# A change to a kernel

A Trainium2 kernel in raw Bass. Each change is traced through the code before it is run; then its result is given, and at the end why.

## The inputs

From the reference program:

~~~python
D_MODEL = 1024
BATCH = 1
SEQ = 512
DEPTH = 2
DEC_BATCH = 1
DEC_SEQ = 32
PAST_LEN = 128
CHUNK = 64
N_EVEN = (DEPTH + 1) // 2
N_ODD = DEPTH // 2
ALPHA = (2 * DEPTH) ** 0.25
BETA = (8 * DEPTH) ** -0.25
LN_EPS = 1e-5
D_MIX = D_MODEL
GLA_HEADS = 4
GLA_DV = D_MIX // 2 // GLA_HEADS
GLA_DK = GLA_DV // 2
GLA_GATE_RANK = 16
GLA_GATE_TAU = 16.0
POOL_GROUPS = 4
POOL_WIDTH = D_MIX // 2
POOL_CH = POOL_WIDTH // POOL_GROUPS
POOL_WINDOWS = (2, 4, 8, 16)
POOL_HIST = 15
D_IN_EVEN = 2 * GLA_HEADS * GLA_DK + 2 * GLA_HEADS * GLA_DV + GLA_GATE_RANK + POOL_WIDTH
MLA_HEADS = 8
MLA_NOPE = 64
MLA_ROPE = 32
MLA_V = 64
MLA_Q_RANK = 256
MLA_KV_RANK = 128
ROPE_THETA = 10000.0
ATTN_Q_BLOCK = 128
MLA_SCALE = (MLA_NOPE + MLA_ROPE) ** -0.5
GMLP_GROUPS = 4
GMLP_WIDTH = D_MIX - MLA_HEADS * MLA_V
GMLP_CH = GMLP_WIDTH // GMLP_GROUPS
GMLP_CHUNK = 128
D_IN_ODD = MLA_Q_RANK + MLA_KV_RANK + MLA_ROPE + 2 * GMLP_WIDTH
N_GROUPS = 4
EXPERTS_PER_GROUP = 8
TOP_K = 2
~~~

The reference program's inputs, by name, type and shape:

~~~text
x_prompt: float32 [1, 512, 1024]
x_sample: float32 [1, 32, 1024]
state_gla: float32 [1, 1, 4, 64, 128]
state_pool: float32 [1, 1, 15, 512]
cache_mla_ckv: float32 [1, 1, 128, 128]
cache_mla_kpe: float32 [1, 1, 128, 32]
w_in_even: float32 [1, 1024, 2064]
w_gate_up: float32 [1, 16, 256]
b_gate: float32 [1, 256]
gla_norm_g: float32 [1, 128]
pool_w: float32 [1, 4, 128, 128]
pool_scale: float32 [1, 512]
w_out_even: float32 [1, 1024, 1024]
w_in_odd: float32 [1, 1024, 1440]
mla_q_norm_g: float32 [1, 256]
mla_w_uq: float32 [1, 256, 768]
mla_kv_norm_g: float32 [1, 128]
mla_w_uk: float32 [1, 128, 512]
mla_w_uv: float32 [1, 128, 512]
gmlp_norm_g: float32 [1, 512]
gmlp_norm_b: float32 [1, 512]
gmlp_ws: float32 [1, 4, 128, 128]
gmlp_bs: float32 [1, 4, 128]
w_out_odd: float32 [1, 1024, 1024]
ln_mix_g: float32 [2, 1024]
ln_mix_b: float32 [2, 1024]
router_group_w: float32 [2, 1024, 4]
router_group_b: float32 [2, 4]
router_expert_w: float32 [2, 1024, 32]
router_expert_b: float32 [2, 32]
expert_w1: float32 [2, 32, 1024, 256]
expert_w3: float32 [2, 32, 1024, 256]
expert_w2: float32 [2, 32, 256, 1024]
ln_ffn_g: float32 [2, 1024]
ln_ffn_b: float32 [2, 1024]
~~~

## The kernel

This version passes the check below. Parts that the changes do not touch are left out, as marked.

~~~python
import concourse.bass as bass
from concourse import mybir
from contextlib import ExitStack
import numpy as np
F32 = mybir.dt.float32
I32 = mybir.dt.int32
U32 = mybir.dt.uint32
ALU = mybir.AluOpType
ACT = mybir.ActivationFunctionType
AX = mybir.AxisListType
P = 128
DM = 1024
KT = DM // P
SEQ, DEC, PAST = 512, 32, 128
TOK = SEQ + DEC
ROWS = [128, 128, 128, 128, 32]
# ... lines 17 to 20 left out
NE, DE = 32, 256
NG, EPG = 4, 8
SLOTS = 64
OVER = 2 * TOK // SLOTS + 1
MAXB = NE + OVER
PAIRS, NPAIR = NE // 2, MAXB // 2
SLOT13, SLOT2 = 3, 4
PEELED = PAIRS - 1
# ... lines 29 to 33 left out
W13, W2 = 2 * KT * 2 * DE, 2 * 2 * DM
SBUF = 16512
MAP = {"ident": 0, "gates": 128, "x_tok": 144, "first": 5264, "second": 5264 + 4 * W13, "rest": 5264 + 4 * W13 + 2 * W2, "end": 53214}
TABLE, ROUTER, INDEX = 5744, 6312, 6640
MH, MN, MR, MV = 8, 64, 32, 64
QW, QR = MN + MR, 256
AW, MW = QR + P + MR, 512
# ... lines 41 to 46 left out
def constant_table():
# ... lines 48 to 55 left out
    valid = tok < TOK
    put(c, "valid", valid * 1.0)
    for layer, order in enumerate(ORDERS):
# ... lines 59 to 63 left out
    for w in (2, 4, 8, 16):
        inside = (i[:, None] <= i[None, :]) & (i[:, None] > i[None, :] - w)
        count = np.minimum(i[None, :] + 1, w)
        put(c, f"first{w}", inside / count - np.eye(P))
        put(c, f"window{w}", inside / w - np.eye(P))
        before = (i[:, None] - P) > (i[None, :] - w)
# ... lines 70 to 74 left out
    pos = np.concatenate([pos, np.zeros(NT * P - TOK)]).astype(np.float32)
# ... lines 76 to 84 left out
    for g in ("all", "route", "even", "rope"):
        first = at
        for name in groups[g]:
            places[name] = (at - first, c[name].shape[1])
            at += c[name].shape[1]
        places["group " + g] = (first, at - first)
    return np.ascontiguousarray(np.concatenate(list(c.values()), 1).astype(np.float32)), places
class Constants:
    def __init__(self, span, S, group, name):
        first, width = S.places["group " + group]
        self.places, self.tile = S.places, span(name, [P, width])
        self.source = S.d["constants"][:, first:first + width]
    def __call__(self, name):
        at, width = self.places[name]
        return self.tile[:, at:at + width]
class Span:
    def __init__(self, nc, prefix, first, last):
        self.nc, self.prefix, self.at, self.last = nc, prefix, first, last
    def __call__(self, name, shape, dt=F32):
        size = -(-int(np.prod(shape[1:])) // 8) * 8
        assert self.at + size <= self.last, (name, self.at, size, self.last)
        tile = self.nc.alloc_sbuf_tensor_at(self.prefix + name, shape, dt, offset=SBUF + 4 * self.at)
        self.at += size
        return tile[:]
def rest(nc, prefix, first, last=None):
    return Span(nc, prefix, MAP["rest"] + first, MAP["end"] if last is None else MAP["rest"] + last)
class Stage(ExitStack):
    def __init__(self, nc, prefix):
        super().__init__()
        self.nc, self.prefix, self.sems = nc, prefix, []
    def sem(self, name):
        self.sems.append(self.nc.alloc_semaphore(self.prefix + "s_" + name))
        return self.sems[-1]
# ... lines 118 to 125 left out
class Chain:
    def __init__(self, sem):
        self.sem, self.n = sem, 0
# ... lines 129 to 132 left out
class Part:
    def __init__(self, sync, scalar, vector, gpsimd, tensor):
        self.sync, self.scalar, self.vector, self.gpsimd, self.tensor = sync, scalar, vector, gpsimd, tensor
class Weights(Stage):
    def __init__(self, nc, S, layer):
        super().__init__(nc, f"w{layer}_")
        self.S, self.layer = S, layer
        self.in13 = [self.sem(f"in13_{j}") for j in range(SLOT13)]
        self.in2 = [self.sem(f"in2_{j}") for j in range(SLOT2)]
    def w13(self, pair, c):
        return self.S.slot13[pair % SLOT13][:, c, :].rearrange("p (i k n) -> p i k n", i=2, k=KT)
    def w2(self, pair, c):
        return self.S.slot2[pair % SLOT2][:, c, :].rearrange("p (f n) -> p f n", f=2)
    def load13(self, sp, pair, experts=None):
        for c in range(2):
            e = 2 * pair + c if experts is None else experts[c]
            for i, name in enumerate(("expert_w1", "expert_w3")):
                sp.dma_start(self.w13(pair, c)[:, i, :, :], self.S.d[name][self.layer, bass.ds(e, 1), :, :].rearrange("e (p k) n -> p (e k) n", k=KT)).then_inc(self.in13[pair % SLOT13], 16)
    def load2(self, sp, pair, experts=None):
# ... lines 152 to 157 left out
class Logits:
    def __init__(self, nc, S, W, order, banks):
        self.nc, self.S, self.W, self.order, self.banks = nc, S, W, order, banks
        prefix = f"lg{W.layer}_"
        self.first, self.width = S.places["group route"]
        self.ring = rest(nc, prefix, 0)("ring", [P, 2, KT, P])
        self.table = rest(nc, prefix, TABLE, ROUTER)("table", [P, self.width])
        small = rest(nc, prefix, ROUTER, INDEX)
        self.wr, self.bias = small("wr", [P, KT, NG + NE]), small("bias", [P, NG + NE])
        self.loaded, self.tabled, self.turned, self.copied, self.ready = (W.sem("logits_" + x) for x in ("loaded", "tabled", "turned", "copied", "ready"))
    def load(self, sp):
        layer = self.W.layer
        sp.dma_start(self.wr[:, :, 0:NG], self.S.d["router_group_w"][layer].rearrange("(k p) n -> p k n", p=P)).then_inc(self.loaded, 16)
        sp.dma_start(self.wr[:, :, NG:], self.S.d["router_expert_w"][layer].rearrange("(k p) n -> p k n", p=P)).then_inc(self.loaded, 16)
        sp.dma_start(self.bias[:, 0:NG], self.S.d["router_group_b"][layer:layer + 1, :].to_broadcast([P, NG])).then_inc(self.tabled, 16)
        sp.dma_start(self.bias[:, NG:], self.S.d["router_expert_b"][layer:layer + 1, :].to_broadcast([P, NE])).then_inc(self.tabled, 16)
    def load_table(self, sp):
        sp.dma_start(self.table[:], self.S.d["constants"][:, self.first:self.first + self.width]).then_inc(self.tabled, 16)
    def constant(self, name):
        at, width = self.S.places[name]
        return self.table[:, at:at + width]
# ... lines 179 to 200 left out
    def product(self, pe, i):
# ... lines 202 to 205 left out
        for k in range(KT):
            mm = self.nc.tensor.matmul(self.place(i, n), self.ring[:, i % 2, k, 0:n], self.wr[:, k, :], start=(k == 0), stop=(k == KT - 1))
        mm.then_inc(self.ready, 1)
def out_products(T, lower, upper, t, catT, wo, rows):
    n = ROWS[t]
    if t < 4:
        for h, bank in enumerate((lower, upper)):
# ... lines 213 to 219 left out
def residual(V, lower, upper, t, x_tok, s):
    n = ROWS[t]
    parts = [(lower[0:n, :], HALF), (upper[0:n, :], HALF)] if t < 4 else [(lower[DEC * q:DEC * (q + 1), 0:256], 256) for q in range(4)]
    for i, (y, width) in enumerate(parts):
        cols = slice(i * width, (i + 1) * width)
# ... lines 225 to 237 left out
class RowNorm:
    def __init__(self, nc, sb, sem, name, ring, small=None):
        self.nc, self.ring = nc, ring
        self.g, self.b = sb(name + "_g", [P, DM]), sb(name + "_b", [P, DM])
        sb = small or sb
        self.st, self.mv, self.rstd = sb(name + "_st", [P, ring, 12]), sb(name + "_mv", [P, ring, 2]), sb(name + "_rstd", [P, ring])
        self.half, self.tmp = sb(name + "_half", [P, ring]), sb(name + "_tmp", [P, ring])
        self.done = sem(name + "_done")
        self.chain = Chain(sem(name + "_dve"))
# ... lines 247 to 259 left out
def out_half(T, lower, upper, t, catT, wo, rows):
    n = ROWS[t]
    if t < 4:
        for h, bank in enumerate((lower, upper)):
# ... lines 264 to 270 left out
def even_mixer(nc, S, W):
# ... lines 272 to 282 left out
    sem, A = W.named("m0_"), MAP["first"]
    sb = Span(nc, "m0_", A, A + 2 * W13)
    w = [sb(f"w{c}", [P, KT, 512]) for c in range(4)]
    wo = Span(nc, "m0_", MAP["second"], MAP["rest"])("wo", [P, KT, DM])
    sb = rest(nc, "m0_", 6016)
    wg = sb("wg", [P, KT, 32])
    wgu = sb("wgu", [P, GH * GK])
    place_one = sb("place_one", [1, 32])
    one_row = sb("one_row", [1, TOK // 2])
    sb = rest(nc, "m0_", 0)
# ... lines 293 to 298 left out
    sb = Span(nc, "m0_", A + 2 * W13, A + 3 * W13)
# ... lines 300 to 308 left out
    gT = e1[:].rearrange("p a m n -> p (a m n)")[:, 0:TOK]
# ... lines 310 to 314 left out
    sb = Span(nc, "m0_", A + 3 * W13, A + 4 * W13)
    xT = sb("xT", [P, KT, TOK])
    ln = RowNorm(nc, sb, sem, "mix", 2)
    W.mixed = ln.done
# ... lines 319 to 325 left out
    def cat(j):
        return xT[:, :, ORDER[j] * P:ORDER[j] * P + ROWS[ORDER[j]]]
    x_in, c_in, g_in, up_in, small, ln_in = [sem(f"x_in{i}") for i in range(3)], sem("c_in"), sem("g_in"), sem("up_in"), sem("small"), sem("ln_in")
    w_in = [sem(f"w_in{c}") for c in range(4)]
# ... lines 330 to 333 left out
    p_k2, a_k2, p_mix, a_mix, p_pool, a_pool = (sem(x) for x in ("p_k2", "a_k2", "p_mix", "a_mix", "p_pool", "a_pool"))
    p_sps, p_oc, d_st, a_sq, a_er, d_o, p_c, a_c = (sem(x) for x in ("p_sps", "p_oc", "d_st", "a_sq", "a_er", "d_o", "p_c", "a_c"))
    p_y, d_y, d_zero, d_gn, d_one = sem("p_y"), sem("d_y"), sem("d_zero"), sem("d_gn"), sem("d_one")
    dch, ach = Chain(sem("d_chain")), Chain(sem("a_chain"))
    D = S.d
    def sync(sp):
        sp.dma_start(S.ident.tile[:], S.ident.source).then_inc(c_in, 16)
        sp.dma_start(x_tok[:, 0:2, :], D["x_prompt"][0, 0:256, :].rearrange("(t p) d -> p t d", p=P)).then_inc(x_in[0], 16)
        sp.dma_start(x_tok[:, 2:4, :], D["x_prompt"][0, 256:512, :].rearrange("(t p) d -> p t d", p=P)).then_inc(x_in[1], 16)
        sp.dma_start(x_tok[0:DEC, 4, :], D["x_sample"][0]).then_inc(x_in[2], 16)
        win = D["w_in_even"][0].rearrange("(k p) n -> p k n", p=P)
        sp.wait_ge(d_zero, 1)
        sp.dma_start(wg[:, :, 0:GR], win[:, :, GCOL:GCOL + GR]).then_inc(g_in, 16)
        for c in range(4):
            sp.dma_start(w[c], win[:, :, COLS[c]:COLS[c] + 512]).then_inc(w_in[c], 16)
# ... lines 349 to 356 stand in the diff
            for h in range(2):
                sp.dma_start(dst[0, 0].rearrange("(m h) k v -> h k m v", h=2)[h], src[64 * h:64 * h + 64, :, h, :]).then_inc(S.out_done, 16)
        for j, t in enumerate(ORDER):
# ... lines 360 to 366 stand in the diff
                W.load2(sp, 1)
            sp.wait_ge(ln.done, j + 1)
            n = ROWS[t]
            sp.dma_start(S.x_rows[t * P:t * P + n, :], x_tok[0:n, t, :]).then_inc(S.x_stored, 16)
        sp.wait_ge(S.out_done, 64)
        W.load2(sp, 2)
        W.load2(sp, 3)
    def scalar(act):
        A = nc.scalar
        def alink(ins):
            act.wait_ge(ach.sem, ach.inc(ins))
        act.wait_ge(d_zero, 2)
        for q in range(4):
            act.dma_start(wgu[32 * q:32 * q + GR, :], D["w_gate_up"][0]).then_inc(up_in, 16)
        act.dma_start(wgu[GR:GR + 1, :], D["b_gate"][0:1, :]).then_inc(up_in, 16)
        act.dma_start(C.tile[:], C.source).then_inc(small, 16)
        act.dma_start(pw[:], D["pool_w"][0].rearrange("g c d -> c g d")).then_inc(small, 16)
        act.dma_start(pscale[:], D["pool_scale"]).then_inc(small, 16)
        act.dma_start(gn[:], D["gla_norm_g"][0:1, :].rearrange("o p -> p o")).then_inc(small, 16)
        act.dma_start(hist, D["state_pool"][0, 0]).then_inc(small, 16)
        act.wait_ge(d_zero, 4)
        for h in range(2):
            act.dma_start(state_s[64 * h:64 * h + 64, :, h, :], D["state_gla"][0, 0].rearrange("(m h) k v -> h k m v", h=2)[h]).then_inc(small, 16)
        for i in range(2 * NT):
# ... lines 391 to 393 left out
            A.activation(xT[:, 4 * h:4 * h + 4, t * P:t * P + n], bank[i % 4][:].rearrange("p (k n) -> p k n", k=4)[:, :, 0:n], ACT.Copy).then_inc(a_xT, 1)
# ... lines 395 to 408 left out
        act.dma_start(ln.g[:], D["ln_mix_g"][0:1, :].to_broadcast([P, DM])).then_inc(ln_in, 16)
        act.dma_start(ln.b[:], D["ln_mix_b"][0:1, :].to_broadcast([P, DM])).then_inc(ln_in, 16)
# ... lines 411 to 427 left out
        for j, t in enumerate(ORDER):
# ... lines 429 to 469 left out
    def vector(dve):
# ... lines 471 to 500 left out
        for j, t in enumerate(ORDER):
# ... lines 502 to 558 left out
    def tensor(pe):
        T = nc.tensor
        pe.wait_ge(c_in, 16)
        for t, n in enumerate(ROWS):
# ... lines 563 to 575 left out
        for h in range(2):
            for k in range(KT):
                q = k % 4
                mm = T.matmul(bank[4 + h][32 * q:32 * q + 32, 0:272], wg[:, k, :], xT[:, k, h * 272:(h + 1) * 272], start=(k < 4), stop=(k >= 4 and q > 0))
            mm = T.matmul(bank[4 + h][0:32, 0:272], place_one[:], one_row[:], start=False, stop=True)
        mm.then_inc(p_g, 1)
        def project(j, c):
            t = ORDER[j]
            n = ROWS[t]
            if j == 0:
                pe.wait_ge(w_in[c], 16)
                if c >= 2:
                    pe.wait_ge(in_sb, c - 1)
            if j == 1:
                pe.wait_ge(in_sb, 3)
                for k in range(KT):
                    for g in range(4):
                        mm = T.matmul(bank[0][DEC * g:DEC * (g + 1), :], xT[:, k, t * P:t * P + n], w[g][:, k, :], start=(k == 0), stop=(k == KT - 1))
# ... lines 594 to 597 left out
            for k in range(KT):
                mm = T.matmul(bank[c % 2][0:n, :], xT[:, k, t * P:t * P + n], w[c][:, k, :], start=(k == 0), stop=(k == KT - 1))
# ... lines 600 to 637 left out
        for t, n in enumerate(ROWS):
# ... lines 639 to 646 left out
        for j, t in enumerate(ORDER):
# ... lines 648 to 693 left out
            for g, win in enumerate((2, 4, 8, 16)):
                now = C(f"first{win}" if t == 0 else f"window{win}")[0:n, 0:n]
                parts = [(xp[0:n, j % 4, g * P:(g + 1) * P], now)]
                if 0 < t < 4:
                    parts.append((xp[:, PLACE[t - 1] % 4, g * P:(g + 1) * P], C(f"before{win}")))
                elif t == 4:
                    parts.append((hist[:, g * P:(g + 1) * P], C(f"history{win}")[0:15, :]))
                for i, (rows, window) in enumerate(parts):
# ... lines 702 to 709 left out
                carried(1)
            between(j, 3)
            pe.wait_ge(d_o, j + 1)
            pe.wait_ge(a_pool, j + 1)
            for m in range(4):
                mm = T.transpose(bank[6][:, m * P:m * P + n], co[0:n, m * P:(m + 1) * P], ident[0:n, 0:n])
            mm.then_inc(p_c, 1)
        out_heads(4)
        pe.wait_ge(d_y, 4)
        pe.wait_ge(d_st, CDONE[NT])
        pe.wait_ge(d_o, NT)
        for i in range(NT):
            pe.wait_ge(ln.done, PLACE[R.order[i]] + 1)
            R.turn(pe, i)
            if i > 0:
# ... lines 725 to 737 stand in the diff
        kT = sb("kT", [P, MH, KEYS])
# ... lines 739 to 759 stand in the diff
            wuv = pb("wuv", [P, MH * MV])
            qg = pb("qg", [P, QR])
            kg = pb("kg", [P, P])
            vg = pb("vg", [P, MW])
            vb = pb("vb", [P, MW])
            wsT = pb("wsT", [P, 4, P])
            bs = pb("bs", [P, 4])
            lat = pb("lat", [P, 2, AW])
            sq = pb("sq", [P, QR])
            ss = pb("ss", [P, 2, 2])
            rs = pb("rs", [P, 2, 2])
            cqn = pb("cqn", [P, 2, QR])
            ckvn = pb("ckvn", [P, NT + 1, P])
            kst = pb("kst", [P, NT + 1, QW])
            rt = pb("rt", [P, 4, MR // 2])
            cqT = pb("cqT", [P, 2, P])
            ckvT = pb("ckvT", [P, KEYS])
            qr = pb("qr", [P, MH, QW])
            qt = pb("qt", [P, 4, MH, MR // 2])
            vst = pb("vst", [P, 6])
            vmv = pb("vmv", [P, 2])
            vve = pb("vve", [P, 1])
            vrs = pb("vrs", [P, 1])
            small, g_zero = sem("small"), sem("g_zero")
            cache_in, ws_in = sem("cache_in"), sem("ws_in")
            p_in, in_sb = sem("p_in"), sem("in_sb")
            p_ws, d_ws, a_ss, d_ss, a_rs, d_n = sem("p_ws"), sem("d_ws"), sem("a_ss"), sem("d_ss"), sem("a_rs"), sem("d_n")
            p_small, a_cqT, p_uq, a_q, d_rope, p_qT, a_qT = (sem(x) for x in ("p_small", "a_cqT", "p_uq", "a_q", "d_rope", "p_qT", "a_qT"))
            d_kpe, d_vv, a_vrs, d_vs, g_vn, p_gate, d_gated = (sem(x) for x in ("d_kpe", "d_vv", "a_vrs", "d_vs", "g_vn", "p_gate", "d_gated"))
            p_k, a_k, p_val, d_val, d_zero = sem("p_k"), sem("a_k"), sem("p_val"), sem("d_val"), sem("d_zero")
            p_key, a_key = sem("p_key"), sem("a_key")
            dch, ach, gch = Chain(sem("d_chain")), Chain(sem("a_chain")), Chain(sem("g_chain"))
# ... lines 792 to 810 stand in the diff
                    load_y(t)
                for t, n in enumerate(ROWS):
                    sp.wait_ge(d_n, t + 1)
                    sp.wait_ge(d_kpe, t + 1)
                    part = (lambda a: a[0, 0, t * P:t * P + n, :]) if t < 4 else (lambda a: a[0, 0])
                    which = "prompt" if t < 4 else "sample"
                    sp.dma_start(part(S.o["mla_ckv_" + which]), ckvn[0:n, t, :]).then_inc(S.out_done, 16)
                    sp.dma_start(part(S.o["mla_kpe_" + which]), kst[0:n, t, MN:QW]).then_inc(S.out_done, 16)
                sp.wait_ge(g_vn, NT)
                sp.dma_start(S.o["gmlp_v_sample"][0, 0], gv[0:DEC, (NT - 1) % 2, :]).then_inc(S.out_done, 16)
                sp.wait_ge(S.out_done, S.OUT_ODD)
            @block.scalar
            def _(act):
# ... lines 824 to 831 stand in the diff
                    if t == 0:
                        act.wait_ge(lnT_w, 32)
                    for k in range(KT):
                        ins = A.activation(xT[:, k, t * P:t * P + n], bank[4 + k // 4][:, (k % 4) * P:(k % 4) * P + n], ACT.Identity,
                                           bias=fbT[:, k:k + 1], scale=fgT[:, k:k + 1])
                    ins.then_inc(a_z, 1)
                def evacuate(t, c):
                    n, i = ROWS[t], 3 * t + c
                    act.wait_ge(p_in, i + 1)
                    src = bank[i % 2][0:n, 0:FW[c]] if t < 4 else bank[0][DEC * c:DEC * (c + 1), 0:FW[c]]
                    if c == 0:
                        if t >= 2:
                            act.wait_ge(d_kpe, t - 1)
                            act.wait_ge(d_n, t - 1)
                        A.activation(lat[0:n, t % 2, :], src, ACT.Copy).then_inc(in_sb, 1)
# ... lines 847 to 873 left out
                act.dma_start(ws[:], D["gmlp_ws"][0].rearrange("g t s -> t g s")).then_inc(ws_in, 16)
                act.dma_start(C.tile[:], C.source).then_inc(ws_in, 16)
                act.dma_start(ckvn[:, NT, :], D["cache_mla_ckv"][0, 0]).then_inc(cache_in, 16)
                act.wait_ge(d_zero, 1)
                act.dma_start(kst[:, NT, MN:QW], D["cache_mla_kpe"][0, 0]).then_inc(cache_in, 16)
                for dst, src in ((qg, D["mla_q_norm_g"][0:1, :].to_broadcast([P, QR])), (kg, D["mla_kv_norm_g"][0:1, :].to_broadcast([P, P])),
                                 (vg, D["gmlp_norm_g"][0:1, :].to_broadcast([P, MW])), (vb, D["gmlp_norm_b"][0:1, :].to_broadcast([P, MW])),
                                 (wuq, D["mla_w_uq"][0].rearrange("(k p) n -> p k n", p=P)), (wuk, D["mla_w_uk"][0]), (wuv, D["mla_w_uv"][0]),
                                 (bs, D["gmlp_bs"])):
# ... lines 883 to 888 left out
                for t, n in enumerate(ROWS):
# ... lines 890 to 928 left out
            def _(dve):
# ... lines 930 to 978 left out
                for t, n in enumerate(ROWS):
# ... lines 980 to 988 left out
                    rotate((kst[0:n, t, MN:MN + R2], kst[0:n, t, MN + R2:QW]), lat[0:n, i, at:at + R2], lat[0:n, i, at + R2:AW],
# ... lines 990 to 1008 left out
                for i, (slot, rows) in enumerate([(t, P) for t in range(4)] + [(4, PAST), (5, DEC)]):
# ... lines 1010 to 1012 left out
            def _(pool):
# ... lines 1014 to 1018 left out
                pool.wait_ge(ln_w, 32)
# ... lines 1020 to 1025 left out
                for t, n in enumerate(ROWS):
# ... lines 1027 to 1034 left out
            def _(pe):
                T = nc.tensor
                def project(t, c):
                    n, i = ROWS[t], 3 * t + c
                    if t == 0:
                        pe.wait_ge(w_in[c], 16)
# ... lines 1041 to 1044 left out
                    if t == 4:
                        for k in range(KT):
                            for g in range(3):
                                mm = T.matmul(bank[0][DEC * g:DEC * (g + 1), 0:FW[g]], xT[:, k, t * P:t * P + n], w[g][:, k, :], start=(k == 0), stop=(k == KT - 1))
                        mm.then_inc(p_in, 3)
                        return
                    for k in range(KT):
                        mm = T.matmul(bank[i % 2][0:n, 0:FW[c]], xT[:, k, t * P:t * P + n], w[c][:, k, :], start=(k == 0), stop=(k == KT - 1))
# ... lines 1053 to 1067 left out
                def turn_z(t):
# ... lines 1069 to 1074 left out
                    for k in range(KT):
# ... lines 1076 to 1086 left out
                for g in range(4):
                    mm = T.transpose(bank[7][:, g * P:(g + 1) * P], ws[:, g, :], ident)
                mm.then_inc(p_ws, 1)
                pe.wait_ge(small, 128)
                for t, n in enumerate(ROWS):
# ... lines 1092 to 1145 left out
                for i, (at, rows) in enumerate([(0, P), (128, P), (256, P), (384, P), (SEQ, PAST), (SEQ + PAST, DEC)]):
# ... lines 1147 to 1149 left out
        if True:
            sem = W.named("m1a_")
            wo = Span(nc, "m1a_", MAP["second"], MAP["rest"])("wo", [P, KT, DM])
            catP = Span(nc, "m1a_", MAP["second"] - KT * P, MAP["second"])("catP", [P, KT, P])
            ab = rest(nc, "m1a_", 0)
            pT = ab("pT", [P, 4, 4, P])
            ln = RowNorm(nc, ab, sem, "mix", 2, rest(nc, "m1a_", INDEX + KT * DEC))
# ... lines 1157 to 1160 left out
            den = ab("den", [P, 2, MH])
            pr = rest(nc, "m1a_", ROUTER - 3 * SEQ, ROUTER)("pr", [P, 3, SEQ])
            assert ab.at <= MAP["rest"] + ROUTER - 3 * SEQ
            catS = rest(nc, "m1a_", INDEX)("catS", [P, KT, DEC])
            wo_in, ln_in = sem("wo_in"), sem("ln_in")
            p_s, d_nb, a_p, p_pT, d_pT, p_o, d_att, p_u, a_u, p_att, a_att, p_y, d_y = (
                sem(x) for x in ("p_s", "d_nb", "a_p", "p_pT", "d_pT", "p_o", "d_att", "p_u", "a_u", "p_att", "a_att", "p_y", "d_y"))
            dch = Chain(sem("d_chain"))
            R = W.logits = Logits(nc, S, W, ORDERS[1], [3, 4, 5, 0])
            items = [(t, h) for t in range(NT) for h in range(MH)]
            KB = [[(k, k * P, P) for k in range(t + 1)] for t in range(4)] + [[(4, SEQ, PAST), (5, SEQ + PAST, DEC)]]
            WIDTH = [sum(r for _, _, r in b) for b in KB]
            N_ITEMS = len(items)
            def sync(sp):
                sp.dma_start(wo[:], D["w_out_odd"][0].rearrange("(k p) n -> p k n", p=P)).then_inc(wo_in, 16)
# ... lines 1176 to 1190 stand in the diff
                        W.load2(sp, 0)
                        W.load2(sp, 1)
                    sp.wait_ge(ln.done, t + 1)
                    sp.dma_start(S.x_rows[t * P:t * P + n, :], x_tok[0:n, t, :]).then_inc(S.x_stored, 16)
            def tensor(pe):
                T = nc.tensor
                def scores(i):
                    t, h = items[i]
                    n, first = ROWS[t], KB[t][0][1]
                    if i >= 3:
                        pe.wait_ge(a_p, i - 2)
                    T.matmul(bank[i % 3][0:n, 0:WIDTH[t]], qT[:, h, t * P:t * P + n], kT[:, h, first:first + WIDTH[t]], start=True, stop=True).then_inc(p_s, 1)
                def turn(i):
                    t, h = items[i]
                    n = ROWS[t]
# ... lines 1206 to 1208 left out
                    for b, (_, at, rows) in enumerate(KB[t]):
                        mm = T.transpose(bank[3 + i % 2][0:rows, b * P:b * P + n], pr[0:n, i % 3, b * P:b * P + rows], ident[0:n, 0:n])
                    mm.then_inc(p_pT, 1)
                def weigh(i):
# ... lines 1213 to 1217 left out
                    for b, (slot, _, rows) in enumerate(KB[t]):
# ... lines 1219 to 1244 left out
                for i, (t, h) in enumerate(items):
# ... lines 1246 to 1286 left out
            def scalar(act):
# ... lines 1288 to 1300 left out
                for i, (t, h) in enumerate(items):
# ... lines 1302 to 1364 left out
                        normalise(t - 1)
                    if h == 7 and t >= 1:
                        output(t - 1)
                    if h == 1 and t >= 2:
                        ln.statistics(dve, t - 2, ROWS[t - 2], x_tok[:, t - 2, :])
                    if h == 2 and t >= 2:
                        if t == 2:
                            dve.wait_ge(ln_in, 32)
                        normed(t - 2)
                normalise(NT - 1)
                ln.statistics(dve, NT - 2, P, x_tok[:, NT - 2, :])
                normed(NT - 2)
                output(NT - 1)
                ln.statistics(dve, NT - 1, DEC, x_tok[:, NT - 1, :])
                normed(NT - 1)
# ... lines 1380 to 1386 stand in the diff
    if True:
        sb = rest(nc, L, INDEX)
        meta = sb("meta", [1, 64], I32)
        need = sb("need", [1, 64], I32)
        gidx = sb("gidx", [P, NPAIR + 2], I32)
        sidx = sb("sidx", [P, NPAIR], I32)
        gcur = sb("e_gcur", [P, 1], I32)
        scur = sb("e_scur", [P, 1], I32)
        xg = rest(nc, L, 0)("e_xg", [P, 2, DM])
        d_meta = W.sem("d_meta")
        xg_in = [W.sem(f"xg_in{j}") for j in range(2)]
        if True:
            rs = W.named("r_")
            R = W.logits
            C, bias = R.constant, R.bias
# ... lines 1402 to 1422 left out
            late = rest(nc, L, 2 * DM, 4 * DM)
            prod = late("r_prod", [P, NT, 2, NE])
            ohp = late("r_ohp", [P, 2 * NT, SLOTS])
            val = late("r_val", [P, 2 * NT, NE])
            ohb, val_more = (late("r_" + x, [P, 2 * NT, OVER]) for x in ("ohb", "val_more"))
            nblkb = late("r_nblkb", [NE, P])
            base = late("r_base", [P, NE])
            cmp9, cmpb = late("r_cmp9", [NE, 9]), late("r_cmpb", [NE, OVER])
# ... lines 1431 to 1434 left out
            def sync(sp):
                pass
            def gpsimd(pool):
                bound = pool.to_reg(TOK - 1)
# ... lines 1439 to 1445 left out
            def tensor(pe):
                T = nc.tensor
                def prefixes(first, last):
                    tiles = A[:, first:last, :].rearrange("p t e -> p (t e)")
                    mm = T.matmul(bank[0][:, first * NE:last * NE], C("tri_strict"), tiles, start=(first == 0), stop=(first == NT - 1), skip_group_check=True)
                    for i in range(first, min(last, NT - 1)):
# ... lines 1452 to 1476 left out
            def vector(dve):
# ... lines 1478 to 1484 left out
                def choose(first, last):
                    s, c = slice(first, last), last - first
                    dve.wait_ge(R.ready, last)
                    full = [i for i in range(first, last) if i != SAMPLE]
                    if first <= SAMPLE < last:
# ... lines 1490 to 1497 left out
                    for i in range(first, last):
                        ins = V.max(gm[:, i, :], g8[:, i, :])
                    link(ins)
                    for i in range(first, last):
# ... lines 1502 to 1505 left out
                    for i in range(first, last):
# ... lines 1507 to 1509 left out
                    for i in range(first, last):
                        ins = V.max(ev[:, i, :], em[:, i, :])
                    link(ins)
                    for i in range(first, last):
# ... lines 1514 to 1585 left out
                V.memset(gidx[:, NPAIR:NPAIR + 2], TOK)
                V.tensor_copy(meta[:, 0:NE], C("iota")[0:1, 0:NE])
                V.tensor_copy(need[:, MAXB:MAXB + NPAIR - PAIRS], C("iota")[0:1, PAIRS:NPAIR])
                V.memset(need[:, PEELED:PEELED + 1], PEELED - SLOT13 + 1)
                V.memset(need[:, MAXB - 1:MAXB], PEELED - SLOT2 + 1)
                V.tensor_scalar(meta[:, NE:MAXB], row, float(NE - 1), None, ALU.min).then_inc(d_meta, 1)
            routing = Part(sync, scalar, vector, gpsimd, tensor)
        if True:
            eb, es = rest(nc, L, 4 * DM, TABLE + 2 * P), W.named("e_")
            ysb = rest(nc, L, 2 * DM)("e_y", [P, 2, DM])
            xT = eb("e_xT", [P, KT, P])
# ... lines 1597 to 1601 left out
            xT_ps, xT_sb, h_ps = es("xT_ps"), es("xT_sb"), es("h_ps")
# ... lines 1603 to 1605 left out
            E.h_ps, E.y_sb, E.xT_sb, E.x_scaled, E.scattered = h_ps, y_sb, xT_sb, es("x_scaled"), es("scattered")
            def sync(sp):
                for b in range(SLOT13, PEELED):
                    sp.wait_ge(h_ps, b - SLOT13 + 1)
                    W.load13(sp, b)
                    if b + SLOT2 - SLOT13 < PEELED:
                        sp.wait_ge(y_ps, b - SLOT13 + 1)
                        W.load2(sp, b - SLOT13 + SLOT2)
                sp.wait_ge(d_meta, 1)
                end = sp.value_load(meta[0:1, MAXB:MAXB + 1], min_val=PAIRS, max_val=NPAIR)
                with sp.Fori(PEELED, end, 1) as b:
                    e = [sp.value_load(meta[0:1, bass.ds(b * 2 + c, 1)], min_val=0, max_val=NE - 1) for c in range(2)]
                    up_done = sp.value_load(need[0:1, bass.ds(b, 1)], min_val=1, max_val=NPAIR)
                    down_done = sp.value_load(need[0:1, bass.ds(b + (MAXB - PAIRS), 1)], min_val=1, max_val=NPAIR)
                    sp.wait_ge(h_ps, up_done)
# ... lines 1621 to 1626 stand in the diff
                gather_bound, scatter_bound = pool.to_reg(TOK - 1), pool.to_reg(2 * TOK - 1)
                def gather(j, index):
                    nc.gpsimd.indirect_dma_start(
                        out=xg[:, j, :], out_offset=None, in_=S.x_rows,
                        in_offset=bass.IndirectOffsetOnAxis(ap=index.bitcast(U32), axis=0),
                        bounds_check=gather_bound, oob_is_err=False).then_inc(xg_in[j], 16)
                def scatter(j, index):
                    nc.gpsimd.indirect_dma_start(
                        out=S.y_rows, out_offset=bass.IndirectOffsetOnAxis(ap=index.bitcast(U32), axis=0),
                        in_=ysb[:, j, :], in_offset=None,
                        bounds_check=scatter_bound, oob_is_err=False).then_inc(y_out[j], 16)
                for b in range(PEELED):
                    if b == 0:
                        pool.wait_ge(xT_ps, 2)
                        gather(0, gidx[:, 2:3])
                    if b + 3 <= PEELED:
# ... lines 1643 to 1648 left out
                with pool.Fori(PEELED, end, 1) as b:
# ... lines 1650 to 1663 left out
            def tensor(pe):
                T = nc.tensor
                def x_transposes(j, ks):
                    for k in ks:
                        mm = T.transpose(X_PS[k // 4][:, (k % 4) * P:(k % 4 + 1) * P], xg[:, j, k:DM:KT], ident)
                        if k % 4 == 3:
                            mm.then_inc(xT_ps, 1)
                def up_products(pair):
                    for k in range(KT):
                        for c in range(2):
                            mm = T.matmul(UP_PS[SLOTS * c:SLOTS * (c + 1), :], xT[:, k, SLOTS * c:SLOTS * (c + 1)],
                                          W.w13(pair, c)[:, :, k, :], start=(k == 0), stop=(k == KT - 1))
                    mm.then_inc(h_ps, 1)
# ... lines 1677 to 1689 left out
                x_transposes(0, range(KT))
# ... lines 1691 to 1694 left out
                for b in range(PEELED):
# ... lines 1696 to 1702 left out
                    x_transposes((b + 1) % 2, range(5, KT))
# ... lines 1704 to 1711 left out
                with pe.Fori(PEELED, end, 1) as b:
                    pe.wait_ge(W.in13[PEELED % SLOT13], (b + (PEELED // SLOT13 + 1 - PEELED)) * 64)
                    pe.wait_ge(xT_sb, b * 2 + 2)
                    up_products(PEELED)
# ... lines 1716 to 1719 left out
                    x_transposes(1, range(5, KT))
                    pe.wait_ge(W.in2[PEELED % SLOT2], (b + (PEELED // SLOT2 + 1 - PEELED)) * 32)
                    pe.wait_ge(hT_sb, b + 1)
                    pe.wait_ge(y_sb, b * 2)
                    down_products(PEELED)
            def scalar(act):
                A = nc.scalar
                def x_copy(turned, h):
                    act.wait_ge(xT_ps, turned)
                    A.activation(xT[:, 4 * h:4 * h + 4, :].rearrange("p k n -> p (k n)"), X_PS[h][:], ACT.Copy).then_inc(xT_sb, 1)
                def swish(done):
                    act.wait_ge(h_ps, done)
# ... lines 1732 to 1737 left out
                for b in range(PEELED):
# ... lines 1739 to 1744 left out
                with act.Fori(PEELED, end, 1) as b:
# ... lines 1746 to 1748 left out
            def vector(dve):
# ... lines 1750 to 1760 left out
                for b in range(PEELED):
                    gate(b + 1)
                    hid_copy(b + 1)
                    if b >= 2:
                        dve.wait_ge(y_out[b % 2], 16 * (b // 2))
                    y_copy(b % 2, b + 1)
                dve.wait_ge(d_meta, 1)
                end = dve.value_load(meta[0:1, MAXB:MAXB + 1], min_val=PAIRS, max_val=NPAIR)
                with dve.Fori(PEELED, end, 1) as b:
                    gate(b + 1)
                    hid_copy(b + 1)
                    dve.wait_ge(y_out[1], b * 16 - 16 * (PAIRS // 2))
                    y_copy(1, b + 1)
            return routing, Part(sync, scalar, vector, gpsimd, tensor)
def last_sum(nc, S, W):
    bank, x_tok, ident, gates, E = S.bank, S.x_tok, S.ident("ident"), S.gates, W.experts
# ... lines 1777 to 1783 stand in the diff
    z = sb("z", [P, NT, DM])
    weight = sb("weight", [P, 2 * NT - 2, P])
    st, mv = sb("st", [P, NT, 12]), sb("mv", [P, NT, 2])
    spare = sb("spare", [P, 1])
    inverse, minus, rstd, shift = (sb(x, [P, NT]) for x in ("inverse", "minus", "rstd", "shift"))
    ln_in, d_weight, p_sum, d_var, a_root, a_norm, d_gain, g_out, d_out, stored = (
        sem(x) for x in ("ln_in", "d_weight", "p_sum", "d_var", "a_root", "a_norm", "d_gain", "g_out", "d_out", "stored"))
    y_in = [sem(f"y_in{t}") for t in range(NT)]
    dch, ach = Chain(sem("d_chain")), Chain(sem("a_chain"))
    def sync(sp):
        sp.wait_ge(E.h_ps, PEELED)
        sp.dma_start(g, S.d["ln_ffn_g"][1:2, :].to_broadcast([P, DM])).then_inc(ln_in, 16)
        sp.dma_start(b, S.d["ln_ffn_b"][1:2, :].to_broadcast([P, DM])).then_inc(ln_in, 16)
        sp.wait_ge(E.scattered, 1)
        for t in (0, SAMPLE, 1, 2, 3):
# ... lines 1799 to 1869 left out
        link(V.scalar_tensor_tensor(s, s, mv[0:n, SAMPLE, 0:1], g[0:n, :], ALU.subtract, ALU.mult))
        dve.wait_ge(a_root, 1)
        V.scalar_tensor_tensor(s, s, rstd[0:n, SAMPLE:], b[0:n, :], ALU.mult, ALU.add).then_inc(d_out, 1)
        summed(0)
        for t in range(1, NT - 1):
            summed(t)
            dve.wait_ge(a_norm, 2 * t)
            V.tensor_tensor(z[:, t - 1, :], z[:, t - 1, :], g, ALU.mult).then_inc(d_gain, 1)
        for h in range(2):
            half = z[:, 3, h * HALF:(h + 1) * HALF]
            dve.wait_ge(a_norm, 7 + h)
            link(V.tensor_tensor(half, half, g[:, h * HALF:(h + 1) * HALF], ALU.mult))
            V.tensor_tensor(half, half, b[:, h * HALF:(h + 1) * HALF], ALU.add).then_inc(d_out, 1)
    def gpsimd(pool):
        pool.wait_ge(ln_in, 32)
        for t in range(3):
# ... lines 1886 to 1891 stand in the diff
        def _(sp):
            for part in parts:
                part.sync(sp)
        @block.scalar
        def _(act):
            for part in parts:
                part.scalar(act)
        @block.vector
        def _(dve):
            for part in parts:
                part.vector(dve)
        @block.gpsimd
        def _(pool):
            for part in parts:
                part.gpsimd(pool)
        @block.tensor
        def _(pe):
            for part in parts:
                part.tensor(pe)
def stream_step(nc, d, o, places):
    with ExitStack() as ctx:
        S = State()
        S.d, S.o, S.places = d, o, places
        S.ident = Constants(Span(nc, "", MAP["ident"], MAP["gates"]), S, "all", "ident")
        S.gates = Span(nc, "", MAP["gates"], MAP["x_tok"])("gates", [P, NT, 2])
# ... lines 1917 to 1926 stand in the diff
        S.y_rows = nc.dram_tensor("y_rows", [2 * TOK, DM], F32, kind="Internal").ap()
# ... lines 1928 to 1936 stand in the diff
                sp.wait_ge(S.out_done, S.OUT_ODD)
                sp.wait_ge(S.out_pool, 32)
class State:
    pass
_OUTS = [("y_prompt", (1, SEQ, DM)), ("y_sample", (1, DEC, DM)),
         ("gla_state_prompt", (1, 1, GH, GK, GV)), ("gla_state_sample", (1, 1, GH, GK, GV)),
         ("pool_state_prompt", (1, 1, 15, 512)), ("pool_state_sample", (1, 1, 15, 512)),
         ("mla_ckv_prompt", (1, 1, SEQ, P)), ("mla_ckv_sample", (1, 1, DEC, P)),
         ("mla_kpe_prompt", (1, 1, SEQ, MR)), ("mla_kpe_sample", (1, 1, DEC, MR)),
         ("gmlp_v_sample", (1, 1, DEC, MW))]
def kernel(**inputs):
    import numpy as _np
    import concourse.bacc as _bacc
    from concourse import mybir as _mybir
    from concourse.bass_utils import run_bass_kernel_spmd as _run
# ... lines 1952 to 1966 left out
~~~

## The check

Each version is built for the chip and then run in the instruction-level simulator with its race detector on. The run must end, and the outputs must be finite and agree with the reference within bounds. A version can fail by a data race, a semaphore race, a deadlock, NaN or inf, wrong values, a read of memory that it has not written, or a refusal by the build. The simulator fills memory that was never written with NaN and refuses most reads of bytes that still belong to an earlier tile.

## Change 1, to the kernel above

~~~diff
--- before.py
+++ after.py
@@ -349,8 +349,8 @@
         sp.dma_start(wo[:], D["w_out_even"][0].rearrange("(k p) n -> p k n", p=P)).then_inc(wo_in, 16)
         sp.wait_ge(p_in, 4 * NT)
         R.load(sp)
-        W.load13(sp, 0)
         W.load13(sp, 1)
+        W.load13(sp, 2)
         for j, dst in ((1, S.o["gla_state_sample"]), (4, S.o["gla_state_prompt"])):
             sp.wait_ge(d_st, CDONE[j + 1])
             src = state_s if j == 1 else state
@@ -360,7 +360,7 @@
             if j == 3:
                 sp.wait_ge(p_c, NT)
                 R.load_table(sp)
-                W.load13(sp, 2)
+                W.load13(sp, 0)
             if j == 4:
                 sp.wait_ge(p_y, NT)
                 W.load2(sp, 0)
@@ -725,13 +725,29 @@
                 R.product(pe, i - 1)
         R.product(pe, NT - 1)
     return Part(sync, scalar, vector, gpsimd, tensor)
+class OddAhead:
+    def __init__(self, nc, ctx, S):
+        self.S, self.width, self.first = S, [AW, MW, MW], [0, AW, AW + MW]
+        front = Span(nc, "m1_", MAP["first"], MAP["first"] + 2 * W13)
+        self.w = [front(f"w{c}", [P, KT, n]) for c, n in enumerate(self.width)]
+        self.xT = front("xT", [P, KT, TOK])
+        self.fgT, self.fbT = front("ffn_gT", [P, KT]), front("ffn_bT", [P, KT])
+        self.w_in = [ctx.enter_context(nc.semaphore(f"odd_w_in{c}")) for c in range(3)]
+        self.lnT_in = ctx.enter_context(nc.semaphore("odd_lnT_in"))
+    def load(self, sp):
+        D = self.S.d
+        sp.dma_start(self.fgT, D["ln_ffn_g"][0].rearrange("(k p) -> p k", p=P), allow_slow_non_contiguous=True).then_inc(self.lnT_in, 16)
+        sp.dma_start(self.fbT, D["ln_ffn_b"][0].rearrange("(k p) -> p k", p=P), allow_slow_non_contiguous=True).then_inc(self.lnT_in, 16)
+        win = D["w_in_odd"][0].rearrange("(k p) n -> p k n", p=P)
+        for c in range(3):
+            sp.dma_start(self.w[c], win[:, :, self.first[c]:self.first[c] + self.width[c]]).then_inc(self.w_in[c], 16)
 def odd_mixer(nc, S, W):
     bank, x_tok, ident, D = S.bank, S.x_tok, S.ident("ident"), S.d
     KEYS = SEQ + PAST + DEC
-    FIRST, FW = [0, AW, AW + MW], [AW, MW, MW]
+    FW = S.odd.width
     KPOS = [0, 128, 256, 384, SEQ + PAST]
     if True:
-        front, late, back = (Span(nc, "m1_", MAP["first"] + i * W13, MAP["first"] + (i + 2) * W13) for i in (0, 2, 4))
+        late, back = (Span(nc, "m1_", MAP["first"] + i * W13, MAP["first"] + (i + 2) * W13) for i in (2, 4))
         sb = late
         back.last = MAP["end"]
         qT = sb("qT", [P, MH, TOK])
@@ -739,21 +755,19 @@
         val = sb("val", [P, NT + 1, MH * MV])
         u = sb("u", [P, NT, MW])
         with Stage(nc, "m1w_") as wc, ExitStack() as inner:
-            w = [front(f"w{c}", [P, KT, FW[c]]) for c in range(3)]
-            xT = front("xT", [P, KT, TOK])
-            w_in = [wc.sem(f"w_in{c}") for c in range(3)]
+            w, w_in, fgT, fbT, lnT_w = S.odd.w, S.odd.w_in, S.odd.fgT, S.odd.fbT, S.odd.lnT_in
+            xT = S.odd.xT
             pc = inner.enter_context(Stage(nc, "m1p_"))
             pb, sem = back, pc.sem
-            ws = front("ws", [P, 4, P])
+            ws = pb("ws", [P, 4, P])
             gv = late("gv", [P, 2, MW])
             C = Constants(pb, S, "rope", "const")
             gates = S.gates
             yin = [val[:, 0:4, :].rearrange("p a n -> p (a n)").rearrange("p (k d) -> p k d", k=2), pb("y1", [P, 2, DM])[:]]
             fg, fb = pb("ffn_g", [P, DM]), pb("ffn_b", [P, DM])
-            fgT, fbT = pb("ffn_gT", [P, KT]), pb("ffn_bT", [P, KT])
             fst, fmv, frs, fhalf, ftmp = pb("fst", [P, 12]), pb("fmv", [P, 2]), pb("frs", [P, 1]), pb("fhalf", [P, 1]), pb("ftmp", [P, 1])
             y_in = [sem("y_in0"), sem("y_in1")]
-            ln_w, lnT_w = sem("ln_w"), sem("lnT_w")
+            ln_w = sem("ln_w")
             d_sum, d_z, p_z, a_z, g_gain, g_tok = (sem(x) for x in ("d_sum", "d_z", "p_z", "a_z", "g_gain", "g_tok"))
             wuq = pb("wuq", [P, 2, MH * QW])
             wuk = pb("wuk", [P, MH * MN])
@@ -792,19 +806,13 @@
             block = pc.enter_context(nc.Block(no_gpsimd_drain=True))
             @block.sync
             def _(sp):
-                win = D["w_in_odd"][0].rearrange("(k p) n -> p k n", p=P)
                 def load_y(t):
                     n = ROWS[t]
                     if t >= 2:
                         sp.wait_ge(d_sum, t - 1)
                     sp.dma_start(yin[t % 2][0:n, :, :], S.y_pairs[t * P:t * P + n, :, :]).then_inc(y_in[t % 2], 16)
-                def load_w(c):
-                    sp.dma_start(w[c], win[:, :, FIRST[c]:FIRST[c] + FW[c]]).then_inc(w_in[c], 16)
                 load_y(0)
-                load_w(0)
                 load_y(1)
-                load_w(1)
-                load_w(2)
                 sp.dma_start(fg[:], D["ln_ffn_g"][0:1, :].to_broadcast([P, DM])).then_inc(ln_w, 16)
                 sp.dma_start(fb[:], D["ln_ffn_b"][0:1, :].to_broadcast([P, DM])).then_inc(ln_w, 16)
                 for t in range(2, NT):
@@ -824,8 +832,6 @@
                 A = nc.scalar
                 def alink(ins):
                     act.wait_ge(ach.sem, ach.inc(ins))
-                act.dma_start(fgT[:], D["ln_ffn_g"][0].rearrange("(k p) -> p k", p=P), allow_slow_non_contiguous=True).then_inc(lnT_w, 16)
-                act.dma_start(fbT[:], D["ln_ffn_b"][0].rearrange("(k p) -> p k", p=P), allow_slow_non_contiguous=True).then_inc(lnT_w, 16)
                 def turned_z(t):
                     n = ROWS[t]
                     act.wait_ge(p_z, t + 1)
@@ -1176,15 +1182,15 @@
                 sp.dma_start(ln.g[:], D["ln_mix_g"][1:2, :].to_broadcast([P, DM])).then_inc(ln_in, 16)
                 sp.dma_start(ln.b[:], D["ln_mix_b"][1:2, :].to_broadcast([P, DM])).then_inc(ln_in, 16)
                 R.load(sp)
-                W.load13(sp, 0)
                 W.load13(sp, 1)
+                W.load13(sp, 2)
                 for t, n in enumerate(ROWS):
                     if t == 3:
                         sp.wait_ge(p_pT, N_ITEMS)
                         R.load_table(sp)
                         sp.wait_ge(p_y, NT - 1)
                         sp.wait_ge(p_o, N_ITEMS)
-                        W.load13(sp, 2)
+                        W.load13(sp, 0)
                         W.load2(sp, 2)
                         W.load2(sp, 3)
                         sp.wait_ge(p_y, NT)
@@ -1380,7 +1386,7 @@
             def gpsimd(pool):
                 pool.wait_ge(ln.done, NT)
             return Part(sync, scalar, vector, gpsimd, tensor)
-def moe(nc, S, W):
+def moe(nc, S, W, after):
     bank, x_tok, ident, gates = S.bank, S.x_tok, S.ident("ident"), S.gates
     layer = W.layer
     L = f"l{layer}_"
@@ -1621,6 +1627,8 @@
                     W.load13(sp, PEELED, e)
                     sp.wait_ge(y_ps, down_done)
                     W.load2(sp, PEELED, e)
+                sp.wait_ge(h_ps, PEELED)
+                after(sp)
             def gpsimd(pool):
                 pool.sem_inc(g_cp, PEELED)
                 pool.sem_inc(s_cp, PEELED)
@@ -1777,7 +1785,7 @@
     sem = W.named("c_")
     FULL, SAMPLE = range(NT - 1), NT - 1
     BANKS = [(6, 7), (2, 3), (4, 5), (0, 1)]
-    sb = Span(nc, "c_", MAP["first"] + W13, MAP["first"] + 3 * W13)
+    sb = Span(nc, "c_", MAP["first"], MAP["first"] + 2 * W13)
     y = sb("y", [P, NT, 2, DM])
     g, b = sb("ffn_g", [P, DM]), sb("ffn_b", [P, DM])
     sb = Span(nc, "c_", MAP["second"], MAP["rest"])
@@ -1886,6 +1894,8 @@
             pool.wait_ge(d_gain, t + 1)
             nc.gpsimd.tensor_tensor(z[:, t, :], z[:, t, :], b, ALU.add).then_inc(g_out, 1)
     return Part(sync, scalar, vector, gpsimd, tensor)
+def nothing_ahead(sp):
+    pass
 def layer_block(nc, *parts):
     with nc.Block(no_gpsimd_drain=True) as block:
         @block.sync
@@ -1917,10 +1927,12 @@
         S.x_tok = Span(nc, "", MAP["x_tok"], MAP["first"])("x_tok", [P, NT, DM])
         weights = Span(nc, "", MAP["first"], MAP["rest"])
         S.slot13 = [weights(f"first{j}", [P, 2, W13 // 2]) for j in range(SLOT13)]
+        S.slot13 = [S.slot13[2], S.slot13[0], S.slot13[1]]
         third = [weights(f"second{j}", [P, 2, W2 // 2]) for j in (2, 3)]
         S.slot2 = [weights(f"second{j}", [P, 2, W2 // 2]) for j in (0, 1)] + third
         S.bank = [ctx.enter_context(nc.psum_tensor(f"bank{i}", [P, 512], F32)) for i in range(8)]
         S.out_done = ctx.enter_context(nc.semaphore("out_done"))
+        S.odd = OddAhead(nc, ctx, S)
         S.x_stored = ctx.enter_context(nc.semaphore("x_stored"))
         S.out_pool = ctx.enter_context(nc.semaphore("out_pool"))
         S.x_rows = nc.dram_tensor("x_rows", [TOK, DM], F32, kind="Internal").ap()
@@ -1928,9 +1940,9 @@
         S.y_pairs = S.y_rows.rearrange("(t k) c -> t k c", k=2)
         S.OUT_ODD = 16 * (4 + 2 * NT + 1)
         with Weights(nc, S, 0) as W:
-            layer_block(nc, even_mixer(nc, S, W), *moe(nc, S, W))
+            layer_block(nc, even_mixer(nc, S, W), *moe(nc, S, W, S.odd.load))
         with Weights(nc, S, 1) as W:
-            layer_block(nc, odd_mixer(nc, S, W), *moe(nc, S, W), last_sum(nc, S, W))
+            layer_block(nc, odd_mixer(nc, S, W), *moe(nc, S, W, nothing_ahead), last_sum(nc, S, W))
         with nc.Block(no_gpsimd_drain=True) as block:
             @block.sync
             def _(sp):
~~~

### Trace

1. Hunks in diff order.
   - `even_mixer` sync loads pairs 1 and 2 early and pair 0 at `j == 3`.
   - New `OddAhead` holds `w`, `xT`, `fgT`, `fbT` at `MAP["first"]`, with semaphores `odd_w_in0..2` and `odd_lnT_in`.
   - `odd_mixer` takes these from `S.odd`; `ws` moves from `front` to `back`, and `fgT`, `fbT` leave `back`.
   - The old loads on sync and scalar go.
   - The second mixer's `load13` order changes the same way.
   - `moe` gains `after`, called after `sp.wait_ge(h_ps, PEELED)`.
   - `last_sum` moves `y`, `g`, `b` down by W13.
   - `S.slot13` is rotated, `S.odd` is created, and the calls pass `S.odd.load` or `nothing_ahead`.

2. Geometry. W13 = 2·8·2·256 = 8192 words and W2 = 4096. Regions R0, R1, R2 are the three W13 blocks from word 5264. `second2` and `second3` fill the fourth block. The rotation `[S.slot13[2], S.slot13[0], S.slot13[1]]` puts index 0 in R2, index 1 in R0 and index 2 in R1. PEELED = 15 and 15 % 3 = 0, so the runtime loop's weights sit in R2. Pairs 13 and 14 are the last users of R0 and R1.

3. Do the early loads in the first mixer now hit live bytes? Pair 1 goes to R0 and pair 2 to R1, after `sp.wait_ge(p_in, 4 * NT)`. Those are the regions that pairs 0 and 1 used at that point before, where `w` of the projections lies (A to A + 2·W13). Pair 0 goes to R2 after `p_c` reaches NT, exactly where pair 2 went before. Physical writes and their waits are the same; only the contents differ.

4. Are the counts per slot still right? Each pair makes 2·2 DMAs of 16, so 64 on `in13[pair % SLOT13]`. Pair 0 raises `in13[0]`, pair 1 `in13[1]`, pair 2 `in13[2]`. Pair 3 reloads index 0 after `h_ps >= 1`, and pair 14 reloads index 2 after `h_ps >= 12`, which is pair 11's product. In the loop at b = 15 the wait is (15 + 5 + 1 − 15)·64 = 384. Index 0 has had pairs 0, 3, 6, 9, 12, which is 320, plus the loop's first load, 384. The sync side waits `need[PEELED]` = 13, pair 12's product. Load order across different indices does not enter these counts.

5. When does `after(sp)` run? It stands outside `with sp.Fori`, behind `sp.wait_ge(h_ps, PEELED)`. `up_products` increments `h_ps` on its last matmul, and the Trainium skill's TensorE page says matmuls start and complete in program order. So a value of 15 means that the products of pairs 0 to 14 are done. R0 and R1 have no reader left, and their load DMAs landed before those products through the `in13` waits. With zero loop trips the wait is still needed and still sufficient. With more trips the `load13` weights arrive in R2 only. `h_ps` has the single tensor-engine incrementer, and the threshold is reached without anything that sync does later, so no cycle forms.

6. Does `OddAhead` stay within R0 and R1? `w` takes 8·416 + 2·8·512 = 3328 + 8192 = 11520 words. `xT` takes 8·544 = 4352, giving 15872, and `fgT` plus `fbT` bring 15888 against 16384. It neither spills into R2, which the loop may still be loading, nor fails the `Span` assertion. Routing and expert scratch use `rest`, so they cannot meet it.

7. `back` grows by 512 − 16 words, so it needs a sum. Its room is 53214 − 38032 = 15182 words, or 60728 bytes.
   - `ws` 512, `y1` 2048, `ffn_g/b` 2048, five small ones 48: 4656.
   - `wuq` 1536, `wuk` 512, `wuv` 512, `qg` 256, `kg` 128, `vg/vb` 1024: 8624.
   - `wsT` 512, `bs` 8, `lat` 832, `sq` 256, `ss/rs` 16: 10248.
   - `cqn` 512, `ckvn` 768, `kst` 576, `rt` 64, `cqT` 256, `ckvT` 672: 13096.
   - `qr` 768, `qt` 512, four small ones 32: 14408 words, 57632 bytes.

   That leaves 774 words, 3096 bytes, for the "rope" constants. Their width is set in lines left out. Cosine and sine of 16 columns over five tiles would be 160 words, but the true total cannot be formed.

8. Removed loads: do the readers still wait? `pe.wait_ge(w_in[c], 16)` at t = 0 uses `S.odd.w_in`; each receives one DMA of 16. `act.wait_ge(lnT_w, 32)` meets two DMAs of 16 on `odd_lnT_in`. These DMAs may still be in flight when the first layer's block ends; their readers wait for the full count, which the skill's DMA page gives as the sign that all data landed. The semaphores come from `nc.semaphore` in the outer context like `out_done`, not from the layer's `Stage`, so the increments are not taken by the layer's stage. No second batch of DMAs uses them, since layer 1 gets `nothing_ahead`.

9. `ws` now loads at word 38032, the old slot 0 of `slot2`, in the odd block. Layer 0's last use of that slot is pair 12; the runtime loop uses index 15 % 4 = 3. The tensor engine waits on the weights before using them, and the block is over before the scalar queue issues `ws`. `ws_in` still counts `ws` and `C`. The transposes of `ws` use the same tile object.

10. Second mixer: `load13(1)` and `load13(2)` write R0 and R1, where `S.odd.w` and `xT` lay. Their users belong to the earlier projection block, as with `front` before. Pair 0 goes to R2, over `qT` and the start of `kT`, after `p_pT`, `p_y` and `p_o`, the old position of pair 2. That move is ordered like its predecessor, through the printed waits.

11. `last_sum` needs 10240 + 2048 = 12288 words from R0. `g`, `b` load after `E.h_ps >= 15`, when index 1 and index 2 are spent. Before the change it used R1 and R2 with index 0 in R0; now the loop's index 0 is in R2 and the sum uses R0 and R1. Leaving the old offset would have met the loop's weights; the changed offset avoids it.

12. Small places. `FIRST` is used only by the removed `load_w` in printed lines. `wc` now holds no semaphore; whether `Stage` closes an empty list cleanly lies in lines 118 to 125, left out. The new semaphores add four to the first layer's load. `fgT`, `fbT` loads move from the scalar to the sync queue with the same access pattern, which stays legal.

13. Weighing: no race, wrong count or overlap was found. The riskiest new access is the prefetch of `S.odd.w` over expert slots while the first layer still runs, closed by `sp.wait_ge(h_ps, PEELED)` together with the rotated `slot13`. The residual doubt is the unseen "rope" width and the empty stage, both build matters. The forecast is a pass.

Verdict before the run: it passes the check (chance of passing: 85 in 100).

### Result

The version passed the check. It also gave the right result on a Trainium2 chip.

## Why change 1 passed

A near version read memory that it had not written, or went out of bounds:

~~~text
RuntimeError: Attempt to read data for sbuf tensor first2_54 (id: 11) accessed memory that's potentially conflicting with
  - c_ffn_b_4517 (line 106, 
~~~

From that version to this one:

~~~diff
--- before.py
+++ after.py
@@ -1786,5 +1786,5 @@
     FULL, SAMPLE = range(NT - 1), NT - 1
     BANKS = [(6, 7), (2, 3), (4, 5), (0, 1)]
-    sb = Span(nc, "c_", MAP["first"] + W13, MAP["first"] + 3 * W13)
+    sb = Span(nc, "c_", MAP["first"], MAP["first"] + 2 * W13)
     y = sb("y", [P, NT, 2, DM])
     g, b = sb("ffn_g", [P, DM]), sb("ffn_b", [P, DM])
~~~

The easiest place to break is the final sum, which loads into expert weight slots while the runtime expert loop may still be reading one. The rotation `[S.slot13[2], S.slot13[0], S.slot13[1]]` puts index 0 on `first2`. Since `PEELED` is 15 and 15 % 3 = 0, every loop trip reads `first2`. `last_sum` issues `ffn_g` and `ffn_b` after only `sp.wait_ge(E.h_ps, PEELED)`. That value proves pairs 0 to 14 done, not pair 15 or later.

The protecting line is `Span(nc, "c_", MAP["first"], MAP["first"] + 2 * W13)`. `y`, `g` and `b` take 10240 + 1024 + 1024 = 12288 words of 16384, all inside `first0` and `first1`, whose last users are pairs 13 and 14.

The near version kept `MAP["first"] + W13`. There `ffn_b` covers words 11264 to 12288 of the span, which are words 3072 to 4096 of `first2`. Its message names exactly that pair of tensors: a read of `first2_54` against `c_ffn_b_4517`. The reader is likely `up_products(PEELED)`; the message names no instruction. Before the change the same offset was safe because index 0 lay on `first0`.

The deciding rule comes from the code: `h_ps >= 15` frees only the slots that the loop does not use. The message confirms it.

The trace in hindsight. Step 11 decided it: "Leaving the old offset would have met the loop's weights" is what the near version did, and the 12288 words recount. Step 5 has one false premise, "With zero loop trips": `end` is loaded with `min_val=PAIRS`, which is 16, so a loop from 15 runs at least once; the conclusion stands. The other numbers recount: 384, 13, 15888, 57632 and 774. Step 13 ranked the weight prefetch as riskiest, but the wait and the rotation that close it did not protect the final sum in the near version, which kept both and failed; the sum also needed the changed offset of step 11. Two doubts rested on left-out lines: the "rope" width in step 7 and the empty stage in step 12. The passing build settles both.

To carry over. When a rotation of weight slots changes which one a runtime loop keeps using, recompute every later buffer that overlays those slots, and check what its wait proves about the loop's slot and not only about the peeled pairs.
